# A change to a kernel

A Trainium2 kernel in Tile. Each change is traced through the code before it is run; then its result is given, and at the end why.

## The inputs

From the reference program:

~~~python
D_MODEL = 1024
BATCH = 1
SEQ = 1024
DEPTH = 1
DEC_BATCH = 8
DEC_SEQ = 1
PAST_LEN = 8192
PAGE_SIZE = 128
RET_HEADS = 4
RET_DK = 128
RET_DV = 256
RET_QK = RET_HEADS * RET_DK
RET_V = RET_HEADS * RET_DV
GDN_HEADS = 8
GDN_DK = 128
GDN_DV = 128
GDN_QK = GDN_HEADS * GDN_DK
GDN_V = GDN_HEADS * GDN_DV
CONV_W = 4
CONV_CH = 2 * GDN_QK + GDN_V
CHUNK = 64
N_MEM = 256
X_HEADS = 4
X_HD = D_MODEL // X_HEADS
D_FF = ((8 * D_MODEL + 3 * 256 - 1) // (3 * 256)) * 256
ROPE_BASE = 10000.0
EPS = 1e-6
IN_SIZES = (RET_QK, RET_QK, RET_V, RET_V, CONV_CH, GDN_V, GDN_HEADS, GDN_HEADS, D_MODEL, D_MODEL)
D_IN = RET_QK * 2 + RET_V * 2 + CONV_CH + GDN_V + 2 * GDN_HEADS + 2 * D_MODEL
kernel_name = 'hybrid_retention_gdn_memxattn_step'
_first_inputs = setup_inputs
~~~

The reference program's inputs, by name, type and shape:

~~~text
x_prompt: float32 [1, 1024, 1024]
x_sample: float32 [8, 1, 1024]
state_ret: float32 [1, 8, 4, 128, 256]
state_gdn: float32 [1, 8, 8, 128, 128]
state_conv: float32 [1, 8, 3, 3072]
cache_mem_k: float32 [1, 8, 256, 4, 256]
cache_mem_v: float32 [1, 8, 256, 4, 256]
mem_prompt: float32 [1, 256, 1024]
norm_mix_g: float32 [1, 1024]
w_in: float32 [1, 1024, 9232]
ret_gn_g: float32 [1, 1024]
w_branch_a: float32 [1, 1024, 1024]
gdn_conv_w: float32 [1, 4, 3072]
gdn_a_log: float32 [1, 8]
gdn_dt_bias: float32 [1, 8]
gdn_norm_g: float32 [1, 128]
w_branch_b: float32 [1, 1024, 1024]
w_out: float32 [1, 1024, 1024]
norm_x_g: float32 [1, 1024]
mem_norm_g: float32 [1, 1024]
w_xq: float32 [1, 1024, 1024]
w_xk: float32 [1, 1024, 1024]
w_xv: float32 [1, 1024, 1024]
w_xo: float32 [1, 1024, 1024]
norm_ffn_g: float32 [1, 1024]
w_gate: float32 [1, 1024, 2816]
w_up: float32 [1, 1024, 2816]
w_down: float32 [1, 2816, 1024]
norm_final_g: float32 [1024]
~~~

## The kernel

This version passes the check below. Parts that the changes do not touch are left out, as marked.

~~~python
import math
from contextlib import ExitStack
import numpy as np
import concourse.bass as bass
import concourse.tile as tile
from concourse import mybir
F32 = mybir.dt.float32
F32R = mybir.dt.float32r
AF = mybir.ActivationFunctionType
ALU = mybir.AluOpType
AX = mybir.AxisListType
PSUM = bass.MemoryType.PSUM
DRAM = bass.MemoryType.DRAM
P = 128
T = 1024
NS = 8
NT = T + NS
D = 1024
KT = D // P
BLK = NT // 3
BLOCKS = [(0, BLK), (BLK, 2 * BLK), (2 * BLK, NT)]
NFF = 22
H = NT // 2
HALVES = [(0, H // 2), (H // 2, H)]
NK = NFF // 2
EPS = 1e-6
RH, RV = 4, 256
GH = 8
NCH = T // P
# ... lines 30 to 63 left out
def layout(i):
# ... lines 65 to 67 left out
    cst, rot, _, _ = constants()
# ... lines 69 to 87 left out
    w_down = a["w_down"][0].reshape(NFF // 2, 2, P, D).swapaxes(0, 1).reshape(NFF * P, D)
# ... lines 89 to 118 left out
def build(tc, io):
    nc = tc.nc
    ve, se, ge = nc.vector, nc.scalar, nc.gpsimd
# ... lines 122 to 131 left out
    _, _, GAM, GAMC = constants()
    dma = nc.sync.dma_start
    with ExitStack() as es:
        def pool(name, bufs=1, space=None, side=None, stack=es):
# ... lines 136 to 144 left out
        wp = pool("wp", 2)
        ev = pool("ev", 2)
        r1s = ExitStack()
        r1p = pool("r1p", 16, side="right", stack=r1s)
# ... lines 149 to 184 left out
        def r1tile(name, dt=F32R):
            return r1p.tile([P, NT], dt, name=name, tag="r1")
        def split(hi, lo, src, scale=None):
            if scale is None:
                se.activation(hi, src, AF.Copy)
                return ve.tensor_tensor(lo, src, hi.bitcast(F32), op=ALU.subtract)
            else:
                se.activation(hi, src, AF.Copy, scale=scale)
                ve.scalar_tensor_tensor(lo, src, scale, hi.bitcast(F32), op0=ALU.mult, op1=ALU.subtract)
# ... lines 194 to 201 left out
            return stage[-1].tile([P, KT, P], F32, name="wf", tag="wf", bufs=1)
        def wsplit(src, kt=KT, m=P):
            wf = staging()[:, :kt, :m]
            wl, wh = (wp.tile([P, KT, P], F32R, name=n, tag=n) for n in ("wl", "wh"))
            dma(out=wf, in_=src)
            se.activation(wh[:, :kt, :m], wf, AF.Copy)
            if wlo[0] is ge:
                pieces(4, wl[:, :kt, :m], wf, wh[:, :kt, :m].bitcast(F32), ALU.subtract)
            else:
                ve.tensor_tensor(wl[:, :kt, :m], wf, wh[:, :kt, :m].bitcast(F32), op=ALU.subtract)
# ... lines 212 to 234 left out
        def mm3(out, wh, wl, xh, xl, cols, kt, m=P, along=True):
# ... lines 236 to 242 left out
        def dense(src, xh, xl, evac, kt=KT, m=P, blocks=BLOCKS, ps=pd):
            wh, wl = wsplit(src, kt, m)
            for a, b in blocks:
                pt = ps()
                last = mm3(pt[:m, :b - a], wh, wl, xh, xl, slice(a, b), kt, m, ps is pd)
# ... lines 248 to 261 left out
        xh = [r1tile(f"x0h{k}") for k in range(KT)]
        xl = [r1tile(f"x0l{k}") for k in range(KT)]
# ... lines 264 to 288 left out
        def side_evac(tl, dst, silu=False, tanh=False, keep=None):
            def f(pt, a, b):
                n = b - a
                e = ev.tile([P, BLK], F32, name=f"ev{tl}", tag="ev")
                ve.tensor_tensor(e[:, :n], pt, rsB[:, a:b], op=ALU.mult)
                if silu:
                    th = ev.tile([P, BLK], F32, name=f"eth{tl}", tag="eth", bufs=1)
# ... lines 296 to 308 left out
        W = T + 4 * NS
        def gtile(tag, name, bufs=1, w=512):
# ... lines 311 to 314 left out
        def load_x(k):
            t = gtile("k", f"xs{k}", 2, NT) if k % 2 else ga.tile([P, W + 3], F32, name=f"xs{k}", tag="pre", bufs=2)
# ... lines 317 to 336 left out
        for k in range(KT):
            for a, b in [(0, NT)] if k else BLOCKS:
                split(xh[k][:, a:b], xl[k][:, a:b], xs[k][:, a:b], gains[:, G_MIX, k:k + 1])
            s = ga.tile([P, W], F32, name=f"xsq{k}", tag="cy")[:, :NT] if k % 2 else gtile("v", f"xsq{k}", 1, NT) if k else sq
# ... lines 341 to 351 left out
        for pt, f, m in zip(pts, (fa, fs), (16, P)):
            for p, (a, b) in zip(pt, BLOCKS):
                f(p[:m, :b - a], a, b)
        pt = pi("pab")
# ... lines 356 to 367 left out
        se.activation(tb, bbv, AF.Exp, scale=-1.0)
        ve.tensor_scalar(tb, tb, 1.0, None, op0=ALU.add)
# ... lines 370 to 372 left out
        se.activation(gg, gg, AF.Exp, scale=-1.0)
        se.activation(ea, adt[:, 0:8], AF.Exp)
        se.activation(gg, gg, AF.Ln, bias=c_one)
        ve.scalar_tensor_tensor(gg, u1, 0.0, gg, op0=ALU.max, op1=ALU.add)
        ve.scalar_tensor_tensor(gg, gg, -1.0, ea.unsqueeze(1).to_broadcast([P, 9, 8]), op0=ALU.mult, op1=ALU.mult)
        gt = small(GH, NCH)
        ve.tensor_copy(gt, gg[:, :8, :].rearrange("p c h -> p h c"))
# ... lines 380 to 382 left out
        gt2 = gt.rearrange("p h c -> p (h c)")
        pt = pi("pg")
# ... lines 385 to 390 left out
        ve.tensor_tensor(fl(ekh), gl, fl(gcum), op=ALU.subtract)
# ... lines 392 to 395 left out
        pt = pi("pgr")
# ... lines 397 to 414 left out
        ve.tensor_scalar(gg5, gg5, 0.5, None, op0=ALU.mult)
        qs, ks, vs, zs = (lp.tile([P, GH, NS], F32, name=n) for n in ("qs", "ks", "vs", "zs"))
        def conv_in(tl, name):
            pre = ga.tile([P, W + 3], F32, name=f"pre{name}", tag="pre", bufs=2)
# ... lines 419 to 431 left out
        def conv_silu(tl, pre, dst, name):
            ch = tl - T_GQ
            cy = ga.tile([P, W], F32, name=f"cy{name}", tag="cy", bufs=1)
            se.activation(cy, pre[:, 0:W], AF.Copy, scale=cw[:, ch, 0:1])
            for i in range(1, 4):
                ve.scalar_tensor_tensor(cy, pre[:, i:i + W], cw[:, ch, i:i + 1], cy, op0=ALU.mult, op1=ALU.add)
# ... lines 438 to 507 left out
        def gdn_back(h):
# ... lines 509 to 518 left out
            S = None
            for u in range(2):
                S, o = yield from gdn_chain(h, u, (*units[u][:2], *kv[u + 1], k, nb, Us[u]), S)
                late.setdefault(h, []).append(o)
            dma(out=io["o_sgdn"][h], in_=S)
            done.add(f"chain {h}")
        def gdn_decay(h, u):
            n = f"{h}_{u}"
            hc = slice(4 * u, 4 * u + 4)
# ... lines 528 to 531 left out
            pieces(2, v4(A), v4(qe), bcol(gcum[:, h, hc]), ALU.subtract)
# ... lines 533 to 537 left out
        def gdn_kk(h, u, k, A, sc8):
            n = f"{h}_{u}"
            hc = slice(4 * u, 4 * u + 4)
# ... lines 541 to 551 left out
            for c in range(4):
                s = slice(c * P, (c + 1) * P)
# ... lines 554 to 581 left out
        def gdn_solve32(h, As):
            scr = dr.tile([NCH, 4, 32, 32], F32, name=f"scr{h}")
            for u in range(2):
                for b in range(4):
                    s = slice(32 * b, 32 * b + 32)
# ... lines 587 to 602 left out
            U = gp.tile([P, NCH, 32], F32, name=f"U32{h}", tag="U32")
            dma(out=U, in_=xsc.rearrange("c p i -> p c i"))
            return U
        def gdn_inverses(h, units, U32):
            cc = lambda t, c: t[:, c * P:(c + 1) * P]
            sh = [P, 4, 4, 32]
            As, Us = [t[2] for t in units], [gtile("U", f"U{h}_{u}", 2) for u in range(2)]
# ... lines 610 to 617 left out
            for lv in range(2):
# ... lines 619 to 632 left out
                for u in range(2):
# ... lines 634 to 636 left out
                    ve.tensor_tensor(odd(Us[u])[:r], odd(Us[u])[:r], pt[:r, :256].rearrange("p (c g i) -> p c g i", c=4, g=2 - lv), op=ALU.subtract)
# ... lines 638 to 641 left out
        def gdn_chain(h, u, unit, S):
            qe, qk, kh, bv, k, nb, U = unit
            pot = po("pot")
            for c in range(4):
                s = slice(c * P, (c + 1) * P)
                R = bv[:, s]
                if S is not None:
                    pv = pst("pkS")[:, :P]
                    te.matmul(pv, lhsT=k[:, u * 512 + c * P:u * 512 + (c + 1) * P], rhs=S, start=True, stop=True)
# ... lines 651 to 654 left out
                te.matmul(pv, lhsT=U[:, s], rhs=R, start=True, stop=True)
                vn = gp.tile([P, P], F32, name=f"vn{h}_{u}_{c}", tag="vn", bufs=2)
                se.activation(vn, pv, AF.Copy)
                if S is not None:
                    te.matmul(pot[:, s], lhsT=S, rhs=qe[:, s], start=True, stop=False)
# ... lines 660 to 662 left out
                te.matmul(pot[:, s], lhsT=vn, rhs=qk[:, s], start=S is None, stop=True)
                Sn = gp.tile([P, P], F32, name=f"S{h}_{u}_{c}", tag="S", bufs=2)
                if S is None:
                    ve.tensor_copy(Sn, pS)
                else:
                    ve.scalar_tensor_tensor(Sn, S, egl[:, h, 4 * u + c:4 * u + c + 1], pS, op0=ALU.mult, op1=ALU.add)
                S = Sn
# ... lines 670 to 674 left out
            return S, oT
        def gdn_outs(h):
# ... lines 677 to 680 left out
            for u in n:
# ... lines 682 to 684 left out
                pieces(2, lo[u], rs[u], hi[u].bitcast(F32), ALU.subtract)
# ... lines 686 to 702 left out
        with tc.manual_schedule(engines={mybir.EngineType.PE}):
            for h in range(GH):
# ... lines 705 to 708 left out
                for i, n in enumerate("kqv"):
# ... lines 710 to 715 left out
                    elif n == "q":
                        side(T_RG + h, rgd[:, h], silu=True, keep=rgs[:, h])
                side(T_Z + h, zd[h], silu=True, keep=zs[:, h])
# ... lines 719 to 739 left out
        e1 = pool("e1", 2)
# ... lines 741 to 749 left out
        def rtile(tag, name, w, bufs=1):
            return rp.tile([P, w], F32, name=name, tag=tag, bufs=bufs)
        def group_norm(pl, o, n, mv, name):
            st6 = pl.tile([P, NCH, 6], F32, name=f"st{name}", tag="st6", bufs=2)
# ... lines 754 to 760 left out
        def swapped(w, t, r):
            for o, i in ((slice(0, 64), slice(64, P)), (slice(64, P), slice(0, 64))):
# ... lines 763 to 766 left out
        ve.tensor_tensor(qks, qkr4, rots[0], op=ALU.mult)
        ve.tensor_tensor(qks, qks, qkw, op=ALU.add)
        qrs, krs = qks[:, 0], qks[:, 1]
        def ret_qk(h, u):
            n = f"{h}_{u}"
            cs = slice(u * 512, u * 512 + 512)
# ... lines 773 to 787 left out
        def halves(tag, name, shape, bufs=1):
            return [rp.tile(shape, F32R, name=f"{name}{t}", tag=f"{tag}{t}", bufs=bufs) for t in "hl"]
        def ret_pre(h, u, qk, v):
# ... lines 791 to 801 left out
            ge.tensor_tensor(qs_[1], q, qs_[0].bitcast(F32), op=ALU.subtract)
# ... lines 803 to 809 left out
            ge.tensor_tensor(scs[1], sc_, scs[0].bitcast(F32), op=ALU.subtract)
# ... lines 811 to 820 left out
        def ret_state(h, u, pre, S):
# ... lines 822 to 824 left out
            S, Sp = S
            ot = rp.tile([P, 4, RV], F32, name=f"ot{n}", tag="ot")
            for c in (0, 2):
# ... lines 828 to 832 left out
                for i in range(2):
                    Sn = rtile("rS", f"rS{n}_{c + i}", RV, 2)
                    if S is None:
                        ve.tensor_copy(Sn, pS[:, i])
                    else:
                        ve.scalar_tensor_tensor(Sn, S, GAMC[h], pS[:, i], op0=ALU.mult, op1=ALU.add)
                    S = Sn
                    if u + c + i < 4:
                        Sps.append(halves("rS", f"rS{n}_{c + i}", [P, RV], 2))
                        split(*Sps[-1], S)
# ... lines 843 to 854 left out
            for c in range(4):
                ve.tensor_scalar(ot[:, c], ot[:, c], mv[:, c, 0:1], mv[:, c, 1:2], op0=ALU.subtract, op1=ALU.mult)
            return (S, Sp), ot
        def ret_out(h, u, ot):
            n = f"{h}_{u}"
            cs = slice(u * 512, u * 512 + 512)
# ... lines 861 to 885 left out
        def ret_states():
            for i, (h, u) in enumerate(units):
# ... lines 888 to 890 left out
                S, outs[i] = yield from ret_state(h, u, pre.pop(i), S if u else (None, None))
                if u:
                    dma(out=io["o_sret"][h], in_=S[0])
# ... lines 894 to 903 left out
        def stile(tag, name, shape, bufs=1):
# ... lines 905 to 909 left out
        ve.tensor_scalar(ksc, krs, SCL, None, op0=ALU.mult)
        dots = stile("dots", "dots", [NS, GH + RH])
        prod = e1.tile([P, BLK], F32, name="prod", tag="gt")[:, :(GH + RH) * NS].rearrange("p (h b) -> p h b", b=NS)
# ... lines 913 to 981 left out
        def gdn_sample(h, r):
# ... lines 983 to 997 left out
            ve.scalar_tensor_tensor(vn, pg[:NS], egs[:, h:h + 1], vr, op0=ALU.mult, op1=ALU.subtract)
# ... lines 999 to 1055 left out
        def ret_samples_out():
# ... lines 1057 to 1061 left out
            ve.tensor_tensor(oTr, oTr, both(mur), op=ALU.subtract)
# ... lines 1063 to 1080 left out
        sqa = e1.tile([P, BLK], F32, name="sqa", tag="gt")[:, :NMEM]
        def memory_in():
            yield "gdn samples"
            for k0 in (0, 4):
# ... lines 1085 to 1087 left out
                for k in range(k0, k0 + 4):
                    g = gains[:, G_MEM, k:k + 1]
                    ge.tensor_scalar(mhl[k], t[:, k - k0], g, None, op0=ALU.mult)
                    ve.scalar_tensor_tensor(mll[k], t[:, k - k0], g, mhl[k].bitcast(F32), op0=ALU.mult, op1=ALU.subtract)
# ... lines 1092 to 1099 left out
        def kv(m, w, val, ps=pd):
            def f(pt, a, b):
                e = ev.tile([P, BLK], F32, name=f"kv{m}", tag="ev")[:, :NMEM]
                ve.tensor_tensor(e, pt, rsm, op=ALU.mult)
                dma(out=io["o_vT" if val else "o_kT"][:, m], in_=e)
                if val:
# ... lines 1106 to 1108 left out
                    v2 = ev.tile([P, BLK], F32, name=f"ve{m}", tag="eth", bufs=1)[:, :NMEM].rearrange("p (j d) -> p j d", j=2)
# ... lines 1110 to 1112 left out
        def branch_b(m):
            def f(pt, a, b):
                n = b - a
                g = e1.tile([P, BLK], F32, name=f"tb{m}", tag="gt")
                dma(out=g[:, :n], in_=tbd[m][:, a:b])
                e = ev.tile([P, BLK], F32, name=f"mb{m}", tag="ev")
# ... lines 1119 to 1121 left out
        with tc.manual_schedule(engines={mybir.EngineType.PE}):
# ... lines 1123 to 1139 left out
            for k in range(KT):
# ... lines 1141 to 1145 left out
                hi, lo = split_in(bd[k], sb[:, 1, k], f"b{k}", r1tile, stile("si0", f"bf{k}", [P, T], 2))
# ... lines 1147 to 1179 left out
        def branch_a(m):
            gh[m], gl_[m] = r1tile(f"mgh{m}"), r1tile(f"mgl{m}")
            def f(pt, a, b):
                n = b - a
                g = e1.tile([P, BLK], F32, name=f"ta{m}", tag="gt")
                dma(out=g[:, :n], in_=tad[m][:, a:b])
                y = e2.tile([P, BLK], F32, name=f"my{m}", tag="my")
                dma(out=y[:, :n], in_=mbd[m][:, a:b])
                e = ev.tile([P, BLK], F32, name=f"ma{m}", tag="ev")
# ... lines 1189 to 1200 left out
        def residual(w, ih, il, old, new_d, gi, new, sq, name):
            oh, ol = [None] * KT, [None] * KT
            def one(m):
                oh[m], ol[m] = new(m)(f"{name}h{m}"), new(m)(f"{name}l{m}")
                def f(pt, a, b):
                    n = b - a
                    y = e2.tile([P, BLK], F32, name=f"xr{m}", tag="my")
                    dma(out=y[:, :n], in_=old(m)[:, a:b])
                    e = ev.tile([P, BLK], F32, name=f"xn{m}", tag="ev")
# ... lines 1210 to 1212 left out
                    q2 = e1.tile([P, BLK], F32, name=f"xq{m}", tag="gt")
# ... lines 1214 to 1229 left out
        def memory_split(name, src, lo):
            f, hi = r1tile(f"{name}f", F32)[:, :T], r1tile(f"{name}h")[:, :T]
# ... lines 1232 to 1238 left out
        def xtile(tag, name, shape, bufs=1):
# ... lines 1240 to 1250 left out
        def attn(h, q, tb):
            ph, pl = (xp.tile([P, 2, 512], F32R, name=f"P{n}{h}_{tb}", tag=f"P{n}", bufs=1) for n in "hl")
            prs = []
            for t2 in range(2):
                pt = pi("psc")
                for j in range(2):
                    c = slice(tb * 512 + t2 * 256 + j * P, tb * 512 + t2 * 256 + (j + 1) * P)
                    for d in range(2):
                        kk = 2 * h + d
                        n = slice((kk % 4) * NMEM, (kk % 4 + 1) * NMEM)
                        three(pt[:, j * NMEM:(j + 1) * NMEM], q[d][0][:, c], q[d][1][:, c], *(t[:, n] for t in mem[f"k{kk // 4}"]), d == 0, d == 1)
                prs.append(softmax(pt.rearrange("p (j n) -> p j n", j=2), P, 2, f"{h}_{tb}_{t2}"))
            for m in range(2):
# ... lines 1264 to 1266 left out
                split(ph[:, m], pl[:, m], pt)
            for d in range(2):
                pt = pi("ppv")
                for m in range(2):
                    n = slice(h * 256 + d * P, h * 256 + (d + 1) * P)
                    three(pt, *(t[:, n] for t in mem[f"v{m}"]), ph[:, m], pl[:, m], m == 0, m == 1)
                c = slice(tb * 512, tb * 512 + 512)
# ... lines 1274 to 1309 left out
        for h in range(4):
            q = [(r1tile(f"qh{2 * h + d}"), r1tile(f"ql{2 * h + d}"), xtile("qs", f"qs{2 * h + d}", [P, NS], 4)) for d in range(2)]
            for d in range(2):
                def f(pt, a, b, q=q[d]):
                    n = min(b, T) - a
                    e = ev.tile([P, BLK], F32, name=f"eq{2 * h + d}", tag="ev")[:, :b - a]
# ... lines 1316 to 1322 left out
            new = r1tile if h < 2 else r2tile
# ... lines 1324 to 1333 left out
        xrd = [[dr.tile([P, 4, H], F32, name=f"x2d{r}{c}") for c in range(2)] for r in range(2)]
        half = lambda c: slice(c * H, (c + 1) * H)
        halves_of = lambda c: [(c * H + a, c * H + b) for a, b in HALVES]
# ... lines 1337 to 1341 left out
        def residual_half(c, ms):
            for m in ms:
                r, j = divmod(m, 4)
                if j % 2 == 0:
                    xr[r][c][j // 2] = pair(r1tile, f"xr{r}{c}{j}", F32)
                def f(pt, a, b, m=m, r=r, j=j):
                    n = b - a
                    y = e2.tile([P, BLK], F32, name=f"xs{m}", tag="my")
                    dma(out=y[:, :n], in_=x1d[m][:, a:b])
                    e = quarter(r, c, j)[:, a - c * H:b - c * H]
                    with tc.high_priority():
                        taken[0] = ve.tensor_tensor(e, pt, y[:, :n], op=ALU.add)
                    dma(out=xrd[r][c][:, j, a - c * H:b - c * H], in_=e)
                    q2 = e1.tile([P, BLK], F32, name=f"xq{m}", tag="gt")
                    se.activation(sqx[:, a:b] if m == 0 else q2[:, :n], e, AF.Square)
                    if m:
                        ge.tensor_tensor(sqx[:, a:b], sqx[:, a:b], q2[:, :n], op=ALU.add)
                    se.activation(e, e, AF.Copy, scale=gains[:, G_FFN, m:m + 1])
                taken[1] = dense(io["w_xo"][m], oh, ol, f, blocks=[(c * H + a, c * H + b) for a, b in HALVES])
        def scale(r, c):
            for i in range(2):
                e = xr[r][c][i]
                ve.tensor_tensor(e, e, rsB[:, half(c)].unsqueeze(1).to_broadcast([P, 2, H]), op=ALU.mult)
        xo = {}
        def operands(p, new, srcs):
            xo[p] = []
            for j, s in enumerate(srcs):
                t = pair(new, f"xo{p}_{j}")
                split(t[:, 0], t[:, 1], s)
                xo[p].append(t)
        quarters = lambda r, c: [quarter(r, c, j) for j in range(4)]
        residual_half(0, range(KT))
        rsnorm(rsB, sqx, D, halves_of(0))
        residual_half(1, range(3))
        with tc.issue_after(taken[0].ins):
            scale(0, 0)
        operands(1, r2tile, quarters(0, 0))
        scale(1, 0)
        operands(2, r2tile, quarters(1, 0))
        residual_half(1, range(3, KT))
        xt3 = [pair(r1tile, f"xt3{i}", F32) for i in range(2)]
        for i in range(2):
            ve.tensor_tensor(xt3[i], xr[1][1][i], xr[0][1][i], op=ALU.subtract)
        ast.close()
        pss.close()
        pds.close()
        psf = pool("psf", 2, PSUM, stack=xst)
        def banks(tag, name):
            return [psf.tile([P, 512], F32, name=f"{name}{i}", tag=tag)[:, :H // 2] for i in range(2)]
        fp = pool("fp", 1, stack=xst)
        def ftile(tag, name, shape, bufs=1, dt=F32):
            return fp.tile(shape, dt, name=name, tag=tag, bufs=bufs)
        stage[:] = [fp, fp, fp, wp]
        nop = [0]
        def wop(name):
            nop[0] += 1
            tag = ("wl", "wh", "wo")[nop[0] % 3]
            t = (ftile(tag, name, [P, KT, P], 2, F32R) if tag == "wo" else wp.tile([P, KT, P], F32R, name=name, tag=tag))
            return t[:, :4], t[:, 4:]
        def wraw(name):
            stage.append(stage.pop(0))
            return stage[-1].tile([P, KT, P], F32, name=name, tag="wf", bufs=1 if stage[-1] is wp else 3)
        def three(out, w, x, s, start, stop):
            te.matmul(out, lhsT=w[0], rhs=x[:, 0, s], start=start, stop=False, skip_group_check=True)
            te.matmul(out, lhsT=w[0], rhs=x[:, 1, s], start=False, stop=False, skip_group_check=True)
            return te.matmul(out, lhsT=w[1], rhs=x[:, 0, s], start=False, stop=stop, skip_group_check=True)
        BANK = {1: "a", 2: "a", 6: "b", 7: "c", 4: "c", 5: "d", 3: "d"}
        BANK1 = {**BANK, 1: "b", 2: "b", 7: "a", 4: "a"}
        hd1 = [dr.tile([P, 1, H], F32, name=f"hda{j}") for j in range(NK)]
        hd2, hd3, hd4 = ([dr.tile([P, 2, H], F32, name=f"hd{n}{j}") for j in range(NK)] for n in "bcd")
        HD = {1: (hd1, 0), 2: (hd2, 0), 3: (hd2, 1), 5: (hd3, 0), 6: (hd3, 1), 7: (hd4, 0), 4: (hd4, 1)}
        wsd = [dr.tile([P, 4, NK, P], F32, name=f"wsd{m}") for m in range(4)]
        WSD = {3: 0, 7: 1, 5: 2, 6: 3}
        hid = [None, None]
        stores = []
        def flush(behind):
            with tc.issue_after(behind.ins):
                for out, in_ in stores:
                    dma(out=out, in_=in_)
            del stores[:]
        def down_weights(m, a, b):
            n = b - a
            t = ftile("sd", f"sd{m}_{a}", [P, 5, 2, P], 2)
            a11, a12, a21, a22, s2 = (t[:, i, :n] for i in range(5))
            for i in range(2):
                dma(out=t[:, 2 * i:2 * i + 2, :n], in_=io["w_down"][m + 4 * i].rearrange("p (e k) c -> p e k c", e=2)[:, :, a:b])
            ge.tensor_tensor(a22, a21, a22, op=ALU.add)
            ge.tensor_tensor(s2, a22, a11, op=ALU.subtract)
            ge.tensor_tensor(a21, a11, a21, op=ALU.subtract)
            ge.tensor_tensor(a12, a12, s2, op=ALU.subtract)
            stores.append((wsd[m][:, :, a:b], t[:, 1:5, :n]))
        chunks = [(m, a, min(a + 2, NK)) for m in range(4) for a in range(0, NK, 2)]
# ... lines 1434 to 1465 stand in the diff
                if p in (4, 7) and first:
                    if self.ft == 1:
                        t = e2.tile([P, NT], F32, name="V1", tag="sqx", bufs=1)
                        self.V = [t[:, a:b] for a, b in HALVES]
                    else:
                        self.V = [e2.tile([P, BLK], F32, name=f"V{self.ft}_{i}", tag="my")[:, :H // 2] for i in range(2)]
                if p == 4:
                    self.W = ftile("W", f"W{self.ft}", [P, H])
                for i, (a, e) in enumerate(HALVES):
                    for k in range(4):
                        last = three(self.at[tag][i], (w[0][:, k], w[1][:, k]), xo[p][k], slice(a, e), first and k == 0, k == 3)
                    self.after(p, i, self.at[tag][i], slice(a, e))
# ... lines 1478 to 1485 stand in the diff
                    ve.tensor_tensor(U, pt, U, op=ALU.add)
                    if 7 in self.seen:
                        ve.tensor_tensor(self.V[i], self.V[i], U, op=ALU.add)
                elif p == 7 and 6 not in self.seen:
                    se.activation(self.V[i], pt, AF.Copy)
# ... lines 1491 to 1506 stand in the diff
                self.done()
            def done(self):
                hid[self.ft % 2], jj = self.t, self.ft // 2
                if self.ft % 2 == 0:
                    stores.append((hd1[jj], self.t[:, half(0)].unsqueeze(1)))
                else:
                    (b11, b12), (b21, b22) = ([x[:, half(c)] for c in range(2)] for x in hid)
                    stores.append((hd2[jj], self.t.rearrange("p (i t) -> p i t", i=2)))
                    ta, tb = (pair(r1tile, f"t{n}{jj}", F32) for n in "ab")
                    for o, x, y in ((ta[:, 0], b12, b11), (ta[:, 1], b22, ta[:, 0]), (tb[:, 0], b22, b12), (tb[:, 1], b21, ta[:, 1])):
                        ge.tensor_tensor(o, x, y, op=ALU.subtract)
                    stores.append((hd3[jj], ta))
                    stores.append((hd4[jj], tb))
                if self.ft > 1 and chunks:
                    for _ in range(2 if len(chunks) > NFF - 1 - self.ft else 1):
                        down_weights(*chunks.pop(0))
        f0 = Pair(0)
        last = f0.product(1)
        with tc.issue_after(last.ins):
            norm = rsnorm(rsB, sqx, D, halves_of(1), lambda name: psf.tile([P, 512], F32, name=name, tag="d"))
        with tc.issue_after(norm.ins):
            f0.product(2)
# ... lines 1529 to 1538 stand in the diff
            for i in range(2):
                x, y = (xr[r][c][i], xr[0][0][i]) if p == 5 else (xr[1][1][i], xr[0][1][i]) if p == 6 else (xr[1][0][i], xr[0][1][i])
                ve.tensor_tensor(xr[r][c][i], x, y, op=ALU.subtract)
            operands(p, new, quarters(r, c))
            if p == 5:
                scale(1, 1)
            for f in fs:
                f.product(p)
        operands(3, r1tile, quarters(1, 1))
        for f, p in ((f0, 3), (f1, 5), (f1, 3)):
# ... lines 1549 to 1555 stand in the diff
        for out, in_ in stores:
            dma(out=out, in_=in_)
        with tc.issue_after(t.silu.ins):
            se.preload_act_table_set("natural_log_exp_and_others")
        sqx = e2.tile([P, NT], F32, name="sqx3", tag="sqx", bufs=1)
        rsB = cp.tile([P, NT], F32, name="rsB3", tag="rsB")
        acc = [[[None, None] for _ in range(2)] for _ in range(2)]
        Us = [pair(r1tile, f"Us{i}", F32) for i in range(2)]
        POOL = 4, 5, 6
        def slot(k, name, dt=F32R):
            return (r1tile if k < 3 else r2tile)(name, dt)
        def total(r, c, m, s):
            x = acc[r][c][m // 2][:, m % 2, s]
            g = slice(c * H + s.start, c * H + s.stop)
            q2 = e1.tile([P, BLK], F32, name=f"fq{m}", tag="gt")[:, :H // 2]
            first = m == 0 and r == c
            se.activation(sqx[:, g] if first else q2, x, AF.Square)
            if not first:
                ge.tensor_tensor(sqx[:, g], sqx[:, g], q2, op=ALU.add)
            k = 4 * r + m
            if k in POOL:
                se.activation(x, x, AF.Copy, scale=gains[:, G_FIN, k:k + 1])
        def down_evac(p, m, i, pt, s):
            def q(r, c):
                return acc[r][c][m // 2][:, m % 2, s]
            u = Us[m // 2][:, m % 2, s]
            if p == 1:
                se.activation(u, pt, AF.Copy)
            elif p in (6, 7):
                ve.tensor_tensor(u, pt, u, op=ALU.add)
                for o in [q(0, 1)] if p == 6 else [q(1, 0), q(1, 1)]:
                    ge.tensor_tensor(o, o, u, op=ALU.add)
            for r, c in {1: [(0, 0)], 2: [(0, 0)], 4: [(1, 0)], 5: [(1, 1), (0, 1)], 3: [(0, 1)]}.get(p, []):
                ve.tensor_tensor(q(r, c), pt, q(r, c), op=ALU.add)
            for pp, r, c in ((2, 0, 0), (4, 1, 0), (5, 1, 1), (3, 0, 1)):
                if p == pp:
                    total(r, c, m, s)
        def finish(c, s):
            a, b = c * H + s.start, c * H + s.stop
            pt = psf.tile([P, 512], F32, name="pn", tag="d")[:, :b - a]
            te.matmul(pt, lhsT=ones, rhs=sqx[:, a:b], start=True, stop=True)
            se.activation(rsB[:, a:b], pt, AF.Ln, scale=1.0 / D, bias=c_eps)
            se.activation(rsB[:, a:b], rsB[:, a:b], AF.Exp, scale=-0.5)
            for k in range(KT):
                x = acc[k // 4][c][k % 4 // 2][:, k % 2, s]
                if k in POOL:
                    ge.tensor_tensor(x, x, rsB[:, a:b], op=ALU.mult)
                else:
                    ve.scalar_tensor_tensor(x, x, gains[:, G_FIN, k:k + 1], rsB[:, a:b], op0=ALU.mult, op1=ALU.mult)
                dma(out=io["yT"][:, k, a:b], in_=x)
        nr = [0]
        def down_operand(p):
            out = []
            src, i = HD[p]
            for k in range(NK):
                nr[0] += 1
                tag, bufs = (("S1", 2), ("S2", 2), ("W", 1), ("sd", 2), ("sd", 2))[nr[0] % 5]
                raw = ftile(tag, f"hr{p}_{k}", [P, H], bufs)
                dma(out=raw, in_=src[k][:, i])
                t = pair(lambda n, dt: slot(k, n, dt), f"ho{p}_{k}")
                split(t[:, 0], t[:, 1], raw)
                out.append(t)
            return out
        def down_weight(p, m, a, b):
            if p in WSD:
                return wsd[m][:, WSD[p], a:b]
            k0 = NK if p in (2, 4) else 0
            return io["w_down"][m + (4 if p == 4 else 0)][:, k0 + a:k0 + b]
        def down_pieces(p, m):
            for a in range(0, NK, 8):
                b = min(a + 8, NK)
                raw = wraw(f"wd{p}_{m}_{a}")
                dma(out=raw[:, :b - a], in_=down_weight(p, m, a, b))
                for a2 in range(a, b, 4):
                    b2 = min(a2 + 4, b)
                    h, l = wop(f"wd{p}_{m}_{a2}")
                    split(h[:, :b2 - a2], l[:, :b2 - a2], raw[:, a2 - a:b2 - a])
                    yield a2, b2, h, l
        tags = "abcd"
        for p in (1, 2, 6, 7, 4, 5):
            x = down_operand(p)
            if p == 1:
                for c in range(2):
                    for r in range(2):
                        for i in range(2):
                            acc[r][c][i] = pair(r1tile, f"acc{r}{c}{i}", F32)
                            dma(out=acc[r][c][i], in_=xrd[r][c][:, 2 * i:2 * i + 2])
            for m in range(4):
                pts = banks(tags[m], f"D{p}_{m}_")
                for a, b, h, l in down_pieces(p, m):
                    for i, (s, e) in enumerate(HALVES):
                        for k in range(a, b):
                            three(pts[i], (h[:, k - a], l[:, k - a]), x[k], slice(s, e), k == 0, k == NK - 1)
                for i, (s, e) in enumerate(HALVES):
                    down_evac(p, m, i, pts[i], slice(s, e))
                if p == 5 and m == 1:
                    for s, e in HALVES:
                        finish(0, slice(s, e))
        x = down_operand(3)
        for i, (s, e) in enumerate(HALVES):
            for m in range(4):
                pt = banks(tags[m], f"E{i}_{m}_")[0]
                for a, b, h, l in down_pieces(3, m):
                    for k in range(a, b):
                        three(pt, (h[:, k - a], l[:, k - a]), x[k], slice(s, e), k == 0, k == NK - 1)
                down_evac(3, m, i, pt, slice(s, e))
            finish(1, slice(s, e))
# ... lines 1663 to 1676 left out
~~~

## The check

Each version is built for the chip and then run in the instruction-level simulator with its race detector on. The run must end, and the outputs must be finite and agree with the reference within bounds. A version can fail by a data race, a semaphore race, a deadlock, NaN or inf, wrong values, a read of memory that it has not written, or a refusal by the build. The simulator fills memory that was never written with NaN and refuses most reads of bytes that still belong to an earlier tile. Tile gives a tile its slot at its first write; tiles of one tag take their slots in the order in which the code first writes them, while other ready work may be reordered; a deadlock over slots is found when the kernel is built.

## Change 1, to the kernel above

~~~diff
--- before.py
+++ after.py
@@ -1434,32 +1434,44 @@
         class Pair:
             def __init__(self, ft):
                 self.ft = ft
-                wg, wu = wraw(f"wg{ft}"), wraw(f"wu{ft}")
+                if ft == 2:
+                    wg, wu = (ftile("sd", f"w{n}{ft}", [P, 5, 2, P], 2).rearrange("p a b c -> p (a b) c")[:, :KT] for n in "gu")
+                else:
+                    wg, wu = wraw(f"wg{ft}"), wraw(f"wu{ft}")
                 dma(out=wg, in_=io["w_gate"][ft])
                 flush(dma(out=wu, in_=io["w_up"][ft]))
                 a11, a12, a21, a22 = wg[:, :4], wg[:, 4:], wu[:, :4], wu[:, 4:]
-                s1, s2 = (ftile(f"S{i}", f"S{i}_{ft}", [P, 4, P], 2) for i in (1, 2))
-                self.srcs = {1: a11, 2: a12, 3: s2, 4: a22, 5: s1, 6: s2, 7: a21}
+                self.raw = a11, a12, a21, a22
+                self.srcs = {1: a11, 2: a12, 4: a22, 7: a21}
+                self.at, self.seen = {}, []
+                if ft == 2:
+                    self.C, self.U = ([pl.tile([P, BLK], F32, name=f"{n}{ft}_{i}", tag=tag)[:, :H // 2] for i in range(2)]
+                                      for n, pl, tag in (("C", e1, "gt"), ("U", ev, "ev")))
+                else:
+                    self.prepare()
+                    self.C, self.U = ([self.t[:, c * H + a:c * H + b] for a, b in HALVES] for c in range(2))
+                if ft < 2:
+                    self.sum(5, 6, 7)
+            def prepare(self):
+                self.t = r1tile(f"hid{self.ft}", F32)
+                a11, a12, a21, a22 = self.raw
+                s1, s2 = (ftile(f"S{i}", f"S{i}_{self.ft}", [P, 4, P], 2) for i in (1, 2))
+                self.srcs.update({3: s2, 5: s1, 6: s2})
                 self.sums = {5: (s1, a21, a22, ALU.add), 6: (s2, s1, a11, ALU.subtract), 7: (a21, a11, a21, ALU.subtract),
                              3: (s2, a12, s2, ALU.subtract)}
-                self.at, self.seen = {}, []
-                if ft < 2:
-                    self.sum(5, 6, 7)
-                self.t = r1tile(f"hid{ft}", F32)
-                up = ev if ft % 2 else e1
-                self.U = [up.tile([P, BLK], F32, name=f"U{ft}_{i}", tag="ev" if ft % 2 else "gt")[:, :H // 2] for i in range(2)]
             def sum(self, *qs):
                 for q in qs:
                     if q in self.sums:
                         o, x, y, op = self.sums.pop(q)
                         (ve if self.ft < 2 and q == 3 else ge).tensor_tensor(o, x, y, op=op)
             def weights(self, p):
-                self.sum(*{6: (5, 6), 7: (5, 7), 5: (5,), 3: (5, 6, 3)}.get(p, ()))
+                if p not in (1, 2):
+                    self.sum(*{6: (5, 6), 7: (5, 7), 5: (5,), 3: (5, 6, 3)}.get(p, ()))
                 w = wop(f"w{p}_{self.ft}")
                 split(*w, self.srcs[p])
                 return w
             def product(self, p):
-                w, tag = self.weights(p), (BANK1 if self.ft == 1 else BANK)[p]
+                w, tag = self.weights(p), "c" if self.ft == 2 and p < 3 else (BANK1 if self.ft == 1 else BANK)[p]
                 first = {2: 1, 4: 7, 7: 4, 5: 3, 3: 5}.get(p) not in self.seen
                 if first:
                     self.at[tag] = banks(tag, f"P{p}_")
@@ -1478,8 +1490,7 @@
                 self.seen.append(p)
                 return last
             def after(self, p, i, pt, s):
-                t, U = self.t, self.U[i]
-                s2 = slice(H + s.start, H + s.stop)
+                U = self.U[i]
                 if p == 1:
                     se.activation(U, pt, AF.Copy)
                 elif p == 6:
@@ -1491,16 +1502,17 @@
                 elif p == 7:
                     ve.tensor_tensor(self.V[i], pt, U, op=ALU.add)
                 elif p == 2:
-                    self.silu = se.activation(t[:, s], pt, AF.Silu)
+                    self.silu = se.activation(self.C[i], pt, AF.Silu)
                 elif p == 5:
                     ve.tensor_tensor(self.V[i], pt, self.V[i], op=ALU.add)
                 elif p == 4:
                     ve.tensor_tensor(self.W[:, s], pt, U, op=ALU.add)
-                    ve.tensor_tensor(t[:, s], self.W[:, s], t[:, s], op=ALU.mult)
+                    ve.tensor_tensor(self.t[:, s], self.W[:, s], self.C[i], op=ALU.mult)
                 else:
-                    ve.tensor_tensor(t[:, s2], pt, U, op=ALU.add)
-                    self.silu = se.activation(t[:, s2], t[:, s2], AF.Silu)
-                    ve.tensor_tensor(t[:, s2], t[:, s2], self.V[i], op=ALU.mult)
+                    y = self.t[:, H + s.start:H + s.stop]
+                    ve.tensor_tensor(y, pt, U, op=ALU.add)
+                    self.silu = se.activation(y, y, AF.Silu)
+                    ve.tensor_tensor(y, y, self.V[i], op=ALU.mult)
             def rest(self, order):
                 for p in order:
                     self.product(p)
@@ -1529,10 +1541,13 @@
         f1 = Pair(1)
         for p in (1, 2):
             f1.product(p)
+        f2 = Pair(2)
+        for p in (1, 2):
+            f2.product(p)
         for x in xt3:
             ve.tensor_tensor(x, x, rsB[:, half(1)].unsqueeze(1).to_broadcast([P, 2, H]), op=ALU.mult)
         operands(7, r2tile, [xt3[j // 2][:, j % 2] for j in range(4)])
-        for f in (f0, f1):
+        for f in (f1, f0):
             f.product(7)
         scale(0, 1)
         for p, new, (r, c), fs in ((5, r2tile, (0, 1), [f0]), (6, r1tile, (0, 1), [f0, f1]), (4, r1tile, (1, 0), [f0, f1])):
@@ -1549,7 +1564,9 @@
             f.product(p)
         f0.done()
         f1.done()
-        for ft in range(2, NFF):
+        f2.prepare()
+        f2.rest((6, 7, 5, 4, 3))
+        for ft in range(3, NFF):
             t = Pair(ft)
             t.rest((1, 6, 7, 2, 5, 4, 3))
         assert not chunks
~~~

### Trace

1. The hunks, in order.
 - `__init__`: for ft 2 the raw weights go to tag "sd" of `fp` instead of `wraw`. C and U of ft 2 go to tags "gt" and "ev"; for all others they are the two halves of `self.t`.
 - `prepare`: holds the `hid` tile, S1/S2 and `sums`.
 - `weights`: no sums for p 1 and 2. `product`: f2's p 1 and 2 use PSUM tag "c".
 - `after`: reads and writes C and U under the new names.
 - Driver: f2 products 1 and 2 come after f1's, product 7 runs f1 before f0, f2 finishes through `prepare` and `rest((6, 7, 5, 4, 3))`, and the loop starts at 3.

2. Raw weights. `stage` is fp, fp, fp, wp, with three "wf" slots in `fp` and one in `wp`. f0 takes two, f1 takes `fp` and `wp`, so all four are held until f0 and f1 end. f2 therefore takes the two "sd" slots. Shape [P,5,2,P] becomes [P,10,P], cut to [P,8,P], the shape `wraw` gave. The tag already had this shape and two slots, so the space does not grow. The next "sd" users are the two `down_weights` of `f2.done()`, traced after f2's p 3, whose sum is the last read of a12. Their slots come free by then.

3. Names before use. For f2, `self.srcs` has 1, 2, 4, 7 at first; `self.sums` and `self.t` do not exist. `if p not in (1, 2)` keeps `sum` away, and `if ft < 2` guards the other call. In `after`, p 1 uses only U and p 2 only C. `prepare` adds 3, 5, 6 before `rest`. Every attribute is defined at its first read.

4. U inside `self.t` for other Pairs. With HALVES (0,258) and (258,516), U[0] is t[:, 516:774] and C[0] is t[:, 0:258]. Does anything overwrite U before its last read? p 1 writes U, p 2 writes C, p 6 updates U, p 7 and 5 touch V. p 4 writes `self.W[:, s]` from U, then `self.t[:, s]` from W and C, the first half only. p 3 writes y = pt + U exactly in place, then Silu and the product with V. U's last read is that instruction. Input and output are the identical range with a PSUM second input, so there is no shifted overlap and only one PSUM input.

5. Arithmetic for f2. Order 1, 2, 6, 7, 5, 4, 3: U = P1; the bank becomes P1+P2 and C takes its Silu; U = P1+P6; V = P7+U; V += P5; W = bank(P7+P4)+U; y = bank(P5+P3)+U. The old order 1, 6, 7, 2, 5, 4, 3 gives the same values, because p 2 reads its bank and not U. The sums: p 6 forms s1, then s2; p 7 forms a21 = a11 - a21 after s1 has read a21; p 3 forms a12 - s2 after the p 6 split. Those hold as well.

6. PSUM. Each of the tags a to d has two slots, and `banks` takes both. f0 1/2 on a, f1 1/2 on b, f2 1/2 on c. At f2 p 2, `first` is false since 1 is in `seen`, and `self.at["c"]` exists. Then f1 p 7 needs a, free after f0's Silu; f0 p 7 needs c, free after f2's Silu, which PE has already fed. f0 p 5 takes d, released by the norm. f0 p 6 takes b after f1's Silu, then f1 p 6 takes b. p 4 continues c for f0 and a for f1. d passes from f0 (5, 3) to f1 (5, 3). f2 then takes b, c and d anew, with `first` true at 6, 7, 5, so start=True comes on k 0. The Trainium skill's PSUM page says a start clears the whole bank's bits; here each open group owns its bank, so no neighbour loses bits.

7. "gt" and "ev". C2_0/C2_1 and U2_0/U2_1 fill both slots of each tag until f2's p 4 and p 3. Is another tile of those tags written between? The printed lines there are the `xt3` multiplications, `operands`, `scale`, the subtractions, products, `prepare` and `done`. V uses "my" or "sqx"; f0 and f1 no longer take "gt" or "ev". `rsnorm` is called earlier. Nothing competes. A slice of 258 columns fits BLK = 344.

8. "sqx", with f1 now first at p 7: V1 is first written by the p 7 Copy. The old `sqx` was last read by the norm, already ahead. V0 uses "my", whose residual tiles are finished.

9. The r1 slots, 16 in all. Operands 6, 4 and 3 hold 4 each = 12 through the whole phase. At f1's end: hid0, hid1, ta0, tb0, so 16. hid2 is the seventeenth. Formerly Pair(2)'s flush put the four stores before hid2's first write. Now that write is f2's p 4 multiply, and the stores are traced only at Pair(3), so code order has a writer ahead of the instruction that frees its slot. Is this a cycle?

10. What the stores need: hid0's store needs f0's results and `issue_after` of the wu3 DMA. The wu3 DMA needs a `fp` "wf" slot. f0's two are free after f0's own splits, with no dependence on hid2. The ta and tb operations read hid0 and hid1, and their slots come before hid2's in tag order (12+2+2 = 16, with `xr` gone). No sync DMA in `f2.rest` precedes wg3. The same flush list also has hid2's store, but the edge is from wu3 to each store, not between stores. So wg3, wu3 and the hid0 store are ready work that can be issued while hid2's write waits. There is no dependency cycle; hid2 takes hid0's slot and hid3 takes hid1's. This rests on the rule that other ready work may be reordered.

11. Earlier r1 pressure: hid0 is now first written at p 1 instead of p 2. Live are 8 `xr`, 2 `xt3` and hid0 = 11, after PE has finished the residual products. f2 has no r1 tile in that phase, so the operand phase peaks as before: after operands 3, 12 + hid0 + hid1 + xr[1][1] (2) = 16.

12. wop and S tags. Weight splits are traced in the same order as the matmuls that use them, the f1/f0 swap included, so "wl", "wh" and "wo" rotate without inversion. S1 and S2 have two slots each; f2's come after f0's last use. Skipping one `wraw` pair turns the stage rotation by two, which swaps which Pairs use `wp`. W has one slot and is freed after each p 4.

13. Weighing: values, banks and names hold. The riskiest access is hid2's first write with 16 r1 slots held by tiles whose stores are traced later; `flush(dma(out=wu, in_=io["w_up"][ft]))` of Pair(3) does not depend on it and can free the slot. The forecast is a pass, with a slot deadlock at build as the remaining danger.

Verdict before the run: it passes the check (chance of passing: 75 in 100).

### Result

The version passed the check.

## Why change 1 passed

A near version deadlocked:

~~~text
DeadlockException: Deadlock detected!
Tile wu6_20757 (needed by I-20759, InstDMACopy from kernel.py::1442) is waiting for a slot of tag 'wf' of pool 'wp' (bufs=1); all of that tag's slots are held by wu4_20253.
Tile tb0_19809 (needed by I-19812, InstTensorTensor from kernel.py::1526) is waiting for a slot of tag 'r1' of pool 'r1p' (bufs=16); all of that tag's slots are held by hid0_19207, hid1_19285, hid2_19350, ta0_19808, xo3_0_19697, xo3_1_19700, xo3_2_19703, xo3_3_19706, xo4_0_19621, xo4_1_19624, xo4_2_19627, xo4_3_19630, xo6_0_19541, xo6_1_19544, xo6_2_19547, xo6_3_19550.
[cut]
~~~

From that version to this one:

~~~diff
--- before.py
+++ after.py
@@ -1445,11 +1445,14 @@
                 self.srcs = {1: a11, 2: a12, 4: a22, 7: a21}
                 self.at, self.seen = {}, []
-                if ft != 2:
+                if ft == 2:
+                    self.C, self.U = ([pl.tile([P, BLK], F32, name=f"{n}{ft}_{i}", tag=tag)[:, :H // 2] for i in range(2)]
+                                      for n, pl, tag in (("C", e1, "gt"), ("U", ev, "ev")))
+                else:
                     self.prepare()
+                    self.C, self.U = ([self.t[:, c * H + a:c * H + b] for a, b in HALVES] for c in range(2))
                 if ft < 2:
                     self.sum(5, 6, 7)
-                self.t = r1tile(f"hid{ft}", F32)
-                self.U = [self.t[:, H + a:H + b] for a, b in HALVES]
             def prepare(self):
+                self.t = r1tile(f"hid{self.ft}", F32)
                 a11, a12, a21, a22 = self.raw
                 s1, s2 = (ftile(f"S{i}", f"S{i}_{self.ft}", [P, 4, P], 2) for i in (1, 2))
@@ -1488,6 +1491,5 @@
                 return last
             def after(self, p, i, pt, s):
-                t, U = self.t, self.U[i]
-                s2 = slice(H + s.start, H + s.stop)
+                U = self.U[i]
                 if p == 1:
                     se.activation(U, pt, AF.Copy)
@@ -1501,14 +1503,15 @@
                     ve.tensor_tensor(self.V[i], pt, U, op=ALU.add)
                 elif p == 2:
-                    self.silu = se.activation(t[:, s], pt, AF.Silu)
+                    self.silu = se.activation(self.C[i], pt, AF.Silu)
                 elif p == 5:
                     ve.tensor_tensor(self.V[i], pt, self.V[i], op=ALU.add)
                 elif p == 4:
                     ve.tensor_tensor(self.W[:, s], pt, U, op=ALU.add)
-                    ve.tensor_tensor(t[:, s], self.W[:, s], t[:, s], op=ALU.mult)
+                    ve.tensor_tensor(self.t[:, s], self.W[:, s], self.C[i], op=ALU.mult)
                 else:
-                    ve.tensor_tensor(t[:, s2], pt, U, op=ALU.add)
-                    self.silu = se.activation(t[:, s2], t[:, s2], AF.Silu)
-                    ve.tensor_tensor(t[:, s2], t[:, s2], self.V[i], op=ALU.mult)
+                    y = self.t[:, H + s.start:H + s.stop]
+                    ve.tensor_tensor(y, pt, U, op=ALU.add)
+                    self.silu = se.activation(y, y, AF.Silu)
+                    ve.tensor_tensor(y, y, self.V[i], op=ALU.mult)
             def rest(self, order):
                 for p in order:
~~~

The riskiest place is tag `r1`, with 16 slots. Operand sets 6, 4 and 3 keep 12 of them through the whole phase. `f1.done()` then needs `ta0` and `tb0` while `hid0` and `hid1` are still read: exactly 16.

In the near version, f2's U was a half of `self.t`, so product 1 wrote `hid2` before `f1.done()`. The message lists `hid0`, `hid1`, `hid2`, `ta0` and twelve `xo` tiles, and `tb0` waits. The subtractions that write `tb0` read `hid0`, `hid1` and `ta0`. The `xo` tiles are needed by every later Pair. `hid2` is not released until Pair 3's `done()` reads it, whose `ta1` and `tb1` come after `tb0` in the tag. No slot can come free. The `wf` wait of `wu6` is likely a consequence.

Here products 1 and 2 of f2 write `e1`'s "gt" and `ev`'s "ev". `self.t = r1tile(f"hid{self.ft}", F32)` stands in `prepare`, and its first write is product 4, after `ta0` and `tb0`. `hid2` then waits for a slot that the stores behind Pair 3's `wu` DMA can free. The rule on slots at first write, in code order within a tag, is given with the check; the message confirms the holders. The original kernel was protected because it built `Pair(2)` after both `done()` calls.

On a chip. No chip run of this version is shown, and a pass in the simulator leaves that open.

The trace in hindsight. The forecast was right. Steps 9 and 10 decided it: they count 12 + 4 = 16 and let `hid2` come seventeenth, after `ta0` and `tb0`. Step 11 adds that "f2 has no r1 tile in that phase", which is what the near version lacked.

Step 10 is false in "No sync DMA in `f2.rest` precedes wg3": `rest` calls `self.done()`, which runs `down_weights` twice (24 chunks against 19), two loads each, so four DMAs are traced before wg3. They wait for the "sd" slots of f2's raw weights, not for `hid2`'s slot, so the conclusion stands. Step 13 is loose in "16 r1 slots held by tiles whose stores are traced later": only `hid0`, `hid1`, `ta0` and `tb0` have such stores, and the other 12 slots hold operands.

The result settles the doubt about stores traced after the waiting write. Step 7 rested partly on `rsnorm`, whose body is left out.

To carry over. When work of a later stage is moved ahead of an earlier stage's end, count the slots of each shared tag at the earlier stage's last allocations, by first write, and, where no slot is to spare and the moved work's tile is held past them, check that its first write in that tag still comes after them.
